# A change to a kernel

A Trainium2 kernel in raw Bass. Each change is traced through the code before it is run; then its result is given, and at the end why.

## The inputs

From the reference program:

~~~python
D_MODEL = 1024
BATCH = 1
SEQ = 512
DEPTH = 2
GRID_W = 64
CTX_LEN = 256
N_MIXERS = 2
CHUNK_A = 128
D_A = 2 * D_MODEL
GROUPS_A = 8
RET_HEADS = 4
RET_DK = D_MODEL // RET_HEADS
RET_DV = 2 * RET_DK
RET_CHUNK = 128
QK_W = RET_HEADS * RET_DK
V_W = RET_HEADS * RET_DV
B_IN_W = 2 * QK_W + 3 * V_W
ROPE_BASE = 10000.0
D_FF = 4 * D_MODEL
LN_EPS = 1e-5
DN_ALPHA = (2 * DEPTH) ** 0.25
DN_BETA = (8 * DEPTH) ** -0.25
N_A_LAYERS = (DEPTH + 1) // 2
N_B_LAYERS = DEPTH // 2
kernel_name = 'hybrid_gmlp_retention_deepnorm_dit'
_drawn_inputs = setup_inputs
def setup_inputs(seed: int = 0) -> dict:
    key = jax.random.key(seed)
    ks = jax.random.split(key, 26)
    f32 = jnp.float32
    def nrm(k, shape, scale=1.0):
        return jax.random.normal(k, shape, f32) * scale
    h_idx = jnp.arange(RET_HEADS, dtype=f32)
    decay_base = -(5.0 + h_idx) * jnp.log(2.0)
    return {
        'x': nrm(ks[0], (BATCH, SEQ, D_MODEL)),
        'c': nrm(ks[1], (BATCH, D_MODEL)),
        'ctx': nrm(ks[2], (BATCH, CTX_LEN, D_MODEL)),
        'c_ctx': nrm(ks[3], (D_MODEL,)),
        'ada_w': nrm(ks[4], (DEPTH, D_MODEL, 6 * D_MODEL), D_MODEL ** -0.5),
        'ada_b': nrm(ks[5], (DEPTH, 6 * D_MODEL), 0.02),
        'ln1_g': 1.0 + nrm(ks[6], (DEPTH, D_MODEL), 0.02),
        'ln1_b': nrm(ks[7], (DEPTH, D_MODEL), 0.02),
        'ln2_g': 1.0 + nrm(ks[8], (DEPTH, D_MODEL), 0.02),
        'ln2_b': nrm(ks[9], (DEPTH, D_MODEL), 0.02),
        'ffn_w1': nrm(ks[10], (DEPTH, D_MODEL, D_FF), D_MODEL ** -0.5),
        'ffn_w2': nrm(ks[11], (DEPTH, D_FF, D_MODEL), D_FF ** -0.5 * DN_BETA),
        'a_w_in': nrm(ks[12], (N_A_LAYERS, D_MODEL, 2 * D_A), D_MODEL ** -0.5),
        'a_b_in': nrm(ks[13], (N_A_LAYERS, 2 * D_A), 0.02),
        'a_ln_g': 1.0 + nrm(ks[14], (N_A_LAYERS, D_A), 0.02),
        'a_ln_b': nrm(ks[15], (N_A_LAYERS, D_A), 0.02),
        'a_w_s': nrm(ks[16], (N_A_LAYERS, GROUPS_A, CHUNK_A, CHUNK_A), CHUNK_A ** -0.5),
        'a_b_s': 1.0 + nrm(ks[17], (N_A_LAYERS, GROUPS_A, CHUNK_A), 0.02),
        'a_w_out': nrm(ks[18], (N_A_LAYERS, D_A, D_MODEL), D_A ** -0.5 * DN_BETA),
        'b_w_in': nrm(ks[19], (N_B_LAYERS, D_MODEL, B_IN_W), D_MODEL ** -0.5),
        'b_decay': jnp.broadcast_to(decay_base, (N_B_LAYERS, 2, RET_HEADS)) + nrm(ks[20], (N_B_LAYERS, 2, RET_HEADS), 0.05),
        'b_w_out': nrm(ks[21], (N_B_LAYERS, V_W, D_MODEL), V_W ** -0.5 * DN_BETA),
    }
def setup_inputs(seed=0):
    import zlib
    import numpy as np
    out = dict(_drawn_inputs(seed))
    spreads = {}
    factors = {'a_b_in': 8.0, 'a_ln_g': 8.0, 'a_ln_b': 8.0, 'a_b_s': 8.0}
    for name, (base, spread) in spreads.items():
        noise = np.random.default_rng([zlib.crc32(name.encode()), seed]).standard_normal(out[name].shape)
        drawn = base * np.exp(spread * noise) if base else spread * noise
        out[name] = jnp.asarray(drawn.astype(out[name].dtype))
    for name, factor in factors.items():
        out[name] = (out[name] * factor).astype(out[name].dtype)
    return out
~~~

## The kernel

This version passes the check below. Parts that the changes do not touch are left out, as marked.

~~~python
import math
from contextlib import ExitStack
import concourse.bass as bass
from concourse import mybir
F32 = mybir.dt.float32
F32R = mybir.dt.float32r
ACT = mybir.ActivationFunctionType
ALU = mybir.AluOpType
P = 128
D = 1024
KC = D // P
LAT, CTX = 4, 2
TILES0 = LAT + CTX
TOK0 = TILES0 * P
TOKL = LAT * P
# ... lines 16 to 20 left out
CH = 4
PIECES_A = 2048 // 512
PIECES_F = 4096 // 512
UNIT = 1024
RAW, SPL = 4, 2
SLOTS_M0, SLOTS_M1 = 8, 4
WIDE_M0, WIDE_M1 = 1024, 6 * D // (4096 // 512)
def _down(tiles, unit):
    out = []
    for half in range(2):
# ... lines 31 to 44 stand in the diff
    return [(f"rows{group}", rows, "A") if n == KC - 1 else (f"mod{group}.{n}", None, None) for n in units]
def _tokens(name, tiles, unit):
    return [(f"unit{unit + q}", None, None) for q in range(3)] + [(f"{name}{t}", t, {"v": "D"}.get(name, "A"))
# ... lines 48 to 64 stand in the diff
_V0 += _mod(2, range(4, 8), 6) + [(f"v{t}", t, "D") for t in range(3, 6)] + [("cols2", 7, "D")]
_V = [("unit0", None, None)] + _mod(0, range(2)) + [("unit1", None, None)] + _mod(0, range(2, 4))
_V += [("unit2", None, None)] + _mod(0, range(4, 8), 6) + [(f"v{t}", t, "D") for t in range(6)] + [("cols0", 7, "D")]
_GMLP = []
# ... lines 69 to 71 left out
_FFN0 = _UP0[0] + _mod(0, range(3)) + _UP0[1] + _mod(0, range(3, 6)) + _UP0[2] + _mod(0, range(6, 8), 4) + _UP0[3]
_FFN0 += [("cols0", 5, "D")]
_FFN1 = [(f"up{c}.0", 4 + c, "A") for c in range(CH)]
_HEAD = [("q0", 4, "D"), ("q1", 5, "D"), ("k0", 6, "D"), ("kc0", 2, "D"), ("k1", 7, "D"), ("kc1", 3, "D")]
# ... lines 76 to 80 left out
PHASES = [
    ("v0", 1, _V0, dict(units=4, stage=2 * KC, full=2 * KC, mods=3)),
# ... lines 83 to 101 stand in the diff
ORDER = [p[0] for p in PHASES]
TRIPS = {p[0]: p[1] for p in PHASES}
STEPS = {p[0]: p[2] for p in PHASES}
PER = {}
for _n, _t, _s, _k in PHASES:
    PER[_n] = dict(step=len(_s), A=sum(s[2] == "A" for s in _s), D=sum(s[2] == "D" for s in _s), units=0, mods=0,
                   stage=0, full=0, add=0)
    PER[_n].update(_k)
BASE = {}
_sum = dict.fromkeys(PER["v"], 0)
for _n in ORDER:
    BASE[_n] = dict(_sum)
# ... lines 114 to 116 left out
def count(kind, phase, i, j):
    return i * PER[phase][kind] + (BASE[phase][kind] + j + 1)
def before(kind, phase, i=0):
    return i * PER[phase][kind] + BASE[phase][kind]
def step_of(phase, i, label):
    return count("step", phase, i, [s[0] for s in STEPS[phase]].index(label))
def drained(phase, i, label):
    steps = STEPS[phase]
    at = [s[0] for s in steps].index(label)
    who = steps[at][2]
    mine = [s[0] for s in steps if s[2] == who]
    if phase in ("heads", "headz"):
        for order in (("kc0", "kc1", "k0", "k1"), ("y2", "ob0")):
            if label in order:
                first = min(mine.index(x) for x in order)
                return who, count(who, phase, i, first + order.index(label))
    return who, count(who, phase, i, mine.index(label))
# ... lines 134 to 137 left out
    at = [s[0] for s in steps].index(label)
    bank = steps[at][1]
# ... lines 140 to 155 left out
def build(nc, w_units, mod0_units, mod1_units, xT_d, x_d, ctx_d, cols_d, cvec_d, wsT_d, bs_d, bv_d, ln_d, decay_d, dist_d, rope_d,
          small_d, out_d):
    keep = ExitStack()
    with keep:
# ... lines 160 to 163 left out
        hT_hi = sb("hT_hi", [P, KC, TOK0], F32R)
        hT_lo = sb("hT_lo", [P, KC, TOK0], F32R)
# ... lines 166 to 170 left out
        stage = sb("stage", [P, 2, 512])
        rbuf = sb("rbuf", [P, 2, 512])
# ... lines 173 to 201 left out
        act_hi0 = sb("act_hi0", [P, CH, TOK0], F32R, layer0)
        act_lo0 = sb("act_lo0", [P, CH, TOK0], F32R, layer0)
# ... lines 204 to 214 left out
        xw0_hi = sb("xw0_hi", [P, 3, UNIT], F32R, in_ffn0)
        xw0_lo = sb("xw0_lo", [P, 3, UNIT], F32R, in_ffn0)
# ... lines 217 to 226 left out
        act_hi1 = pa_hi[:, 0:CH * 512].rearrange("p (c t) -> p c t", c=CH)
        act_lo1 = pa_lo[:, 0:CH * 512].rearrange("p (c t) -> p c t", c=CH)
# ... lines 229 to 243 left out
        xw1_hi = sb("xw1_hi", [P, 3, UNIT], F32R, layer1)
        xw1_lo = sb("xw1_lo", [P, 3, UNIT], F32R, layer1)
        layer1.close()
        bank = [keep.enter_context(nc.psum_tensor(f"bank{b}", [P, 512], F32)) for b in range(8)]
# ... lines 248 to 260 left out
        lo_done = sem("lo_done")
        pe_step = sem("pe_step")
        act_drain = sem("act_drain")
        dve_drain = sem("dve_drain")
        stage_full = sem("stage_full")
        stage_hi = sem("stage_hi")
        stage_lo = sem("stage_lo")
# ... lines 268 to 270 left out
        rows_out = sem("rows_out")
# ... lines 272 to 299 left out
        COLS = {"ln0a": (colS, colB), "ln0b": (colS, colB), "ln1a": (colS1, colB1)}
# ... lines 301 to 306 left out
            return gate_lat if t < LAT else gate_ctx
# ... lines 308 to 319 stand in the diff
            return before("mods", phase, i) + (g - (BASE["ffn0"]["mods"] if phase in ("ffn0", "ffn0z") else 0))
# ... lines 321 to 335 left out
        UNIT_END = {
# ... lines 337 to 341 left out
            "heads": ["q0", "q1", "kc0", "kc1", "unit4", "unit5", "unit6", f"v{TILES0 - 1}", "unit8", "unit9",
                      "unit10", f"gf{LAT - 1}", "unit12", "unit13", "unit14", f"gb{LAT - 1}", "unit16",
                      f"down0.{LAT - 1}", "unit18", f"down1.{LAT - 1}"],
# ... lines 345 to 350 stand in the diff
            def weights(u, i=0, per=0):
                if u >= RAW:
                    sp.wait_ge(lo_done, i * per + (u - RAW + 1))
                sp.dma_start(raw[:, u % RAW, :], w_units[i * per + u]).then_inc(w_in[u % RAW], 16)
# ... lines 355 to 364 left out
            def store_gate(r, layer, part, groups):
                for v in range(groups):
                    sp.dma_start(rows_d[r, v, :].rearrange("(j p) -> p j", p=P),
                                 modc[:, layer, 8 * part:8 * part + 8, v], allow_slow_non_contiguous=True)                        .then_inc(rows_out, 16)
# ... lines 369 to 399 left out
            for k in range(4):
                weights(4 + k)
                for n in (2 * k, 2 * k + 1):
# ... lines 403 to 408 stand in the diff
                    for n in (2 * k, 2 * k + 1):
# ... lines 410 to 413 left out
            sp.wait_ge(pe_step, step_of("v", 2, "rows0"))
            sp.dma_start(wsT[:, :, :], wsT_d).then_inc(const_in, 16)
# ... lines 416 to 424 stand in the diff
                    weights(at + RAW + k, i, 8)
            at = BASE["ffn0"]["units"]
            for u in range(at - RAW, at):
                weights(u)
            sp.wait_ge(pe_step, step_of("gmlpz", 0, "s3.1"))
            load_lnbc(lnbc0, 0)
            for n in range(SLOTS_M1):
# ... lines 432 to 437 stand in the diff
                for k in range(8):
# ... lines 439 to 452 left out
            sp.wait_ge(dve_drain, drained("ffn0z", 0, f"down1.{LAT - 1}")[1])
            load_gate(2, 1)
            def weights_from(first, n):
                with nc.sync.Fori(0, n // RAW) as i:
                    for k in range(RAW):
# ... lines 458 to 464 stand in the diff
            weights(at)
            weights(at + 1)
            sp.wait_ge(dve_drain, drained("headz", 0, "down1.0")[1])
# ... lines 468 to 481 left out
        def _(pe):
            def free(phase, i, label):
                for who, value in occupants(phase, i, label):
                    pe.wait_ge(DRAIN[who], value)
            def mm3(out, s_hi, s_lo, m_hi, m_lo, first, last):
                nc.tensor.matmul(out, s_hi, m_hi, start=first, stop=False)
                nc.tensor.matmul(out, s_hi, m_lo, start=False, stop=False)
                return nc.tensor.matmul(out, s_lo, m_hi, start=False, stop=last)
# ... lines 490 to 526 left out
            def down(phase, i, k0, tiles, a_hi, a_lo, ready, late=None):
                for half in range(2):
                    for q in range(2):
# ... lines 530 to 532 left out
                        def part(t, kks):
                            for kk in kks:
                                c = 2 * q + kk
                                if half == 0:
                                    ready(c, t)
                                if c == 0:
                                    free(phase, i, f"down{half}.{t}")
                                tt = slice(t * P, (t + 1) * P)
                                n = slice(kk * 512, (kk + 1) * 512)
                                last = mm3(bank[t][:, :], a_hi[:, c, tt], a_lo[:, c, tt], hi[:, n],
                                           lo[:, n], c == 0, c == CH - 1)
                            return last
# ... lines 545 to 560 left out
                        elif half == 0 and q == 1:
                            for t in range(tiles):
                                part(t, [0])
                            for t in range(tiles):
                                part(t, [1]).then_inc(pe_step, 1)
                        else:
                            for t in range(tiles):
                                last = part(t, [0, 1])
                                if q == 1:
# ... lines 570 to 576 stand in the diff
                    k = k0 + 2 * half + q
                    if k not in seen:
                        seen.add(k)
                        pe.wait_ge(lo_done, before("units", phase) + (k + 1))
                    hi, lo = halves_of(phase, k)
# ... lines 582 to 601 left out
                for n, t in enumerate(order):
                    if t >= LAT:
# ... lines 604 to 613 stand in the diff
            def mods(phase, i, g, units, rows):
# ... lines 615 to 636 left out
            def ln(phase, g, kcs):
                t0, t1 = LN_GROUPS[phase][g]
                if g == 0:
                    pe.wait_ge(xn_ready, XN_BASE[phase] + (t1 - t0))
                else:
# ... lines 642 to 648 stand in the diff
                                                   res(t)[:, kc * P:(kc + 1) * P], ident[:, :])
                    last.then_inc(pe_step, 1)
# ... lines 651 to 661 left out
            def part(g, units):
                return lambda: mods("v0", 0, g, units, 6)
# ... lines 664 to 669 left out
                def part(units):
                    return lambda: mods("v", i, 0, units, 6)
# ... lines 672 to 679 left out
            for p in range(PIECES_A):
# ... lines 681 to 693 left out
                def ready(c, t):
                    if t in (0, 3):
                        pe.wait_ge(stage_lo, count("stage", phase, i, 2 * c + t // 3))
# ... lines 697 to 704 stand in the diff
                    feature_unit(phase, p, c, [(f"up{c}.0", 0, HALF0), (f"up{c}.1", HALF0, TOK0)],
# ... lines 706 to 709 left out
                def ready(c, t):
                    if t in (0, 3):
                        pe.wait_ge(stage_lo, count("stage", phase, p, 2 * c + t // 3))
# ... lines 713 to 724 stand in the diff
                             ln_between("ln0b") if fresh else None)
# ... lines 726 to 750 left out
                def transpose_y(t):
                    free(phase, h, f"y{t}")
                    pe.wait_ge(y_step, n * 8 + (LAT + LAT - t))
                    for j in range(CH):
                        last = nc.tensor.transpose(bank[4 + t][:, j * P:(j + 1) * P], y[:, t, j * P:(j + 1) * P],
                                                   ident[:, :])
                    last.then_inc(pe_step, 1)
# ... lines 758 to 770 left out
                def ready(c, t):
                    if c is None:
                        transpose_y(0)
                    if c == 0:
                        pe.wait_ge(*named(drained(phase, h, f"y{t}")))
# ... lines 776 to 804 stand in the diff
                for c in range(2 if first else 0, CH):
                    feature_unit(phase, p, c, [(f"up{c}.0", 0, TOKL)])
# ... lines 807 to 818 stand in the diff
        def _(act):
            def split_hi(phase, i, k, used):
                if isinstance(i, int) and count("units", phase, i, k) > TOTAL["units"]:
                    return
                s, value = unit_in(phase, i, k)
                act.wait_ge(w_in[s], value)
                if used is not None:
                    act.wait_ge(pe_step, used)
                nc.scalar.activation(halves_of(phase, k)[0], raw[:, s, :], ACT.Copy).then_inc(hi_done, 1)
            def stage_split(phase, i, j, out, width):
                q = BASE[phase]["stage"] + j
                src = stage[:, q % 2, 0:width]
                if len(out.shape) == 3:
                    src = src.rearrange("p (a b) -> p a b", a=out.shape[1])
                nc.scalar.activation(out, src, ACT.Copy).then_inc(stage_hi, 1)
            def used_unit(phase, i, k):
                return step_of(phase, i, UNIT_END[phase][k])
            def mod_rows(phase, i, g, out, b, used):
                act.wait_ge(pe_step, step_of(phase, i, f"rows{g}"))
# ... lines 838 to 847 stand in the diff
            def ln(phase, last_phase, next_phase):
                for n, t in enumerate(LN_ORDER[phase][:LN_ACT[phase]]):
# ... lines 850 to 859 stand in the diff
                    v, w = (0 if t0 < LAT else 1), (t1 - t0) * P
                    for kc in range(0, KC, 2):
# ... lines 862 to 868 stand in the diff
                                             bias=shift[:, kc, v:v + 1], scale=scale[:, kc, v:v + 1])\
                            .then_inc(act_drain, 1)
                        b, at = ln_at(phase, g, odd)
# ... lines 872 to 878 stand in the diff
            act.wait_ge(cvec_in, 16)
# ... lines 880 to 924 left out
            for p in range(PIECES_A):
                phase, i = ("gmlp", p) if p < PIECES_A - 1 else ("gmlpz", 0)
                begin = before("step", phase, i)
                for c in range(CH):
# ... lines 929 to 936 left out
                    for g in range(2):
                        j = 2 * c + g
                        act.wait_ge(stage_full, count("full", phase, i, j))
# ... lines 940 to 942 left out
                else:
# ... lines 944 to 957 stand in the diff
                        j = groups * c + g
                        q = BASE[phase]["stage"] + j
                        act.wait_ge(pe_step, step_of(phase, i, f"up{c}.{g}"))
                        act.wait_ge(stage_full, before("full", phase, i) + (j - 1))
                        b = bank[6 + g] if groups == 2 else bank[4 + c]
                        nc.scalar.activation(rbuf[:, q % 2, 0:width], b[:, 0:width], ACT.Relu).then_inc(act_drain, 1)
                    for g in range(groups):
                        j = groups * c + g
                        act.wait_ge(stage_full, count("full", phase, i, j))
# ... lines 967 to 973 stand in the diff
                ffn("ffn0", p, 2, HALF0, act_hi0)
# ... lines 975 to 977 left out
            def head(phase, i, h):
# ... lines 979 to 1028 left out
                if phase == "heads":
                    split_hi(phase, i, 17, used_unit(phase, i, 15))
# ... lines 1031 to 1036 stand in the diff
                    nc.scalar.activation(gs[:, t, :], bank[t][:, :], ACT.Silu).then_inc(act_drain, 1)
                for t in reversed(range(LAT)):
                    act.wait_ge(pe_step, step_of(phase, i, f"y{t}"))
# ... lines 1040 to 1044 left out
                        split_hi(phase, i, k, used_unit(phase, i, k - 2))
            with nc.scalar.Fori(0, HEADS - 1) as h:
# ... lines 1047 to 1054 stand in the diff
        def _(dve):
            tt = nc.vector.tensor_tensor
            ts = nc.vector.tensor_scalar
            stt = nc.vector.scalar_tensor_tensor
            def f32(ap):
                return ap.bitcast(F32)
            def split_lo(phase, i, k):
                if isinstance(i, int) and count("units", phase, i, k) > TOTAL["units"]:
                    return
                dve.wait_ge(hi_done, count("units", phase, i, k))
                s, _ = unit_in(phase, i, k)
                hi, lo = halves_of(phase, k)
                tt(lo, raw[:, s, :], f32(hi), ALU.subtract).then_inc(lo_done, 1)
# ... lines 1068 to 1113 left out
            def normalise(phase, t, ready):
                dve.wait_ge(rstd_ready, BASE_STAT[phase] + t + 1)
                ts(res(t), res(t), mv[:, t, 0:1], rstd[:, t:t + 1], ALU.subtract, ALU.mult).then_inc(ready, 1)
            def negative_bias(phase, n):
                if n < LN_ACT[phase]:
                    t = LN_ORDER[phase][n]
# ... lines 1120 to 1147 stand in the diff
                e = BASE[phase]["add"] + half * tiles + t
                dve.wait_ge(pe_step, step_of(phase, i, f"down{half}.{t}"))
                if not (isinstance(i, int) and e + i * PER[phase]["add"] < 2):
                    dve.wait_ge(res_added, count("add", phase, i, half * tiles + t) - 2)
# ... lines 1152 to 1176 left out
            def second_half(phase, n, ln_phase):
                t = LN_ORDER[ln_phase][n]
                dve.wait_ge(res_added, before("add", phase) + 2 * n + 2)
                statistics([res(t)[:, 512:1024]], t, BASE_STAT[ln_phase] + n, 1)
            def normalise(ln_phase, n):
# ... lines 1182 to 1202 stand in the diff
                order = LN_ORDER["ln1b"]
# ... lines 1204 to 1207 left out
                def shift(t, c):
# ... lines 1209 to 1317 left out
            for p in range(PIECES_A):
# ... lines 1319 to 1344 left out
                    down(phase, i, CH, TILES0, lambda: normalise_v(p + 1))
# ... lines 1346 to 1359 stand in the diff
                        j = groups * c + g
                        q = BASE[phase]["stage"] + j
                        st = stage_slot(phase, i, j, width)
                        dve.wait_ge(act_drain, drained(phase, i, f"up{c}.{g}")[1])
# ... lines 1364 to 1368 left out
                if phase == "ffn0":
# ... lines 1370 to 1376 stand in the diff
            dve.wait_ge(gate_in, 64)
            with nc.vector.Fori(0, PIECES_F - 1) as p:
                ffn("ffn0", p, 2, HALF0, act_hi0, act_lo0, TILES0)
            dve.wait_ge(dve_drain, before("D", "ffn0z"))
# ... lines 1381 to 1389 stand in the diff
            dve.wait_ge(dec_in, 32)
            dve.wait_ge(lg_dve, 6)
            def head(phase, i, h):
                def rotate(r, a, b, scale, j, at_q):
                    t1, t2 = bank[a[1]][:, :], bank[b[1]][:, :]
# ... lines 1395 to 1459 left out
                split_lo(phase, i, 17)
# ... lines 1461 to 1466 stand in the diff
                       f32(act_hi1[:, :, t * P:(t + 1) * P]), ALU.subtract).then_inc(dve_drain, 1)
# ... lines 1468 to 1485 left out
                if phase == "heads":
                    down(phase, i, 16, LAT)
                    split_lo(phase, i, 21)
# ... lines 1489 to 1499 stand in the diff
        @block.gpsimd
        def _(pool):
# ... lines 1502 to 1513 left out
                    pool.wait_ge(res_added, count("add", phase, i, j) - 2 * tiles)
                r = res(t)[:, half * 512:(half + 1) * 512]
                gt(r, r, gy[:, e % 2, :], ALU.add).then_inc(res_added, 1)
            def add(phase, i, tiles):
                for half in range(2):
                    for t in range(tiles):
                        add_one(phase, i, half, t, tiles)
# ... lines 1521 to 1534 left out
            def ln(phase, k, lnbc, tiles):
                pool.wait_ge(lnbc_scaled, k + 1)
                pool.wait_ge(stage_lo, before("stage", phase) + 2 * KC)
                for t in range(tiles):
                    for h in range(2):
                        c = slice(h * 512, (h + 1) * 512)
                        gt(res(t)[:, c], res(t)[:, c], lnbc[:, 0, c], ALU.mult).then_inc(res_mul, 1)
                        pool.wait_ge(res_mul, 2 * (BASE_RES[phase] - TILES0 + t) + h + 1)
                        last = gt(res(t)[:, c], res(t)[:, c], lnbc[:, 1, c], ALU.add)
                    last.then_inc(res_base, 1)
# ... lines 1545 to 1573 left out
            pool.wait_ge(y_step, 8 * HEADS)
# ... lines 1575 to 1581 stand in the diff
    import numpy as _np
# ... lines 1583 to 1652 left out
~~~

## The check

Each version is built for the chip and then run in the instruction-level simulator with its race detector on. The run must end, and the outputs must be finite and agree with the reference within bounds. A version can fail by a data race, a semaphore race, a deadlock, NaN or inf, wrong values, a read of memory that it has not written, or a refusal by the build. The simulator fills memory that was never written with NaN and refuses most reads of bytes that still belong to an earlier tile. The race detector takes semaphore waits and drains, with what follows from them, as order. Queue order serves between TensorE's matmuls and transposes, except in the row-tile case below; on another engine it does not order a compute instruction's write after an earlier compute instruction's read, whatever the distance. It also counts as data races, when nothing orders them, two engines on one PSUM bank and 32-partition quadrant, reads included; two matmuls from different row tiles of one tiling mode into one bank and quadrant; and two Pool instructions in which different Q7 cores both read or both write the same 16 partitions, the cores being counted from each operand's start partition. A wait on an engine's compute instruction covers its earlier compute instructions. Most reads of SBUF or PSUM bytes last written under another tensor's name are refused, padding included.

## Change 1, to the kernel above

~~~diff
--- before.py
+++ after.py
@@ -31,14 +31,19 @@
         out.append((f"unit{unit + 2 * half}", None, None))
         out += [(f"down{half}.{t}", t, "D") for t in range(tiles)]
     return out
-def _blocks(order, unit, half1, swept):
+def _blocks(order, unit, half1, swept, phase=None):
     out = []
+    early = [(f"ln0.{kc}", ln_at(phase, 0, kc)[0], "AD"[kc]) for kc in range(2)] if phase else []
     for n, t in enumerate(order):
         if n == swept:
             out.append((f"unit{unit}", None, None))
+        if t == order[-1] and len(order) > LAT:
+            out += early
         out.append((f"down0.{t}", t if t < LAT else half1[t] - 1, "D"))
         if t == order[-1]:
             out.append((f"unit{unit + 2}", None, None))
+            if len(order) == LAT:
+                out += early
         out.append((f"down1.{t}", half1[t], "D"))
     return out
 def _mod(group, units, rows=None):
@@ -48,17 +53,21 @@
                                                                   for t in range(tiles)]
 LN_GROUPS = {"ln0a": [(0, LAT), (LAT, TILES0)], "ln0b": [(0, LAT), (LAT, TILES0)], "ln1a": [(2, LAT), (0, 2)]}
 LN_ORDER = {"ln0a": list(range(TILES0)), "ln0b": list(range(TILES0)), "ln1a": [3, 2, 1, 0], "ln1b": [0, 1, 2, 3]}
-LN_ACT = {"ln0a": 4, "ln0b": 4, "ln1a": 3}
+LN_ACT = {"ln0a": 4, "ln0b": 4, "ln1a": 2}
+LAST_OF = {"ln0a": "gmlpz", "ln0b": "ffn0z", "ln1a": "headz"}
 LN_BANKS = {"ln0a": ([4, 5, 2, 3], [0, 1, 4, 5]), "ln0b": ([6, 7, 2, 3], [0, 1, 6, 7]),
             "ln1a": ([1, 2, 3, 7], [0, 6, 1, 2])}
 HALF1 = {"gmlpz": {0: 4, 1: 5, 2: 4, 3: 5, 4: 3, 5: 1}, "ffn0z": {0: 4, 1: 5, 2: 4, 3: 5, 4: 3, 5: 1},
          "headz": {3: 7, 2: 6, 1: 7, 0: 6}, "ffn1z": {0: 4, 1: 5, 2: 6, 3: 7}}
+def ln_in(phase, g, kc):
+    return LAST_OF[phase] if g == 0 and kc < 2 else phase
 def ln_at(phase, g, kc):
     t0, t1 = LN_GROUPS[phase][g]
     banks = LN_BANKS[phase][g]
     return (banks[kc % 4], 0) if t1 - t0 == 4 else (banks[kc // 2], kc % 2 * 2 * P)
 def _ln(phase):
-    return [(f"ln{g}.{kc}", ln_at(phase, g, kc)[0], "AD"[kc % 2]) for g in range(2) for kc in range(KC)]
+    return [(f"ln{g}.{kc}", ln_at(phase, g, kc)[0], "AD"[kc % 2]) for g in range(2) for kc in range(KC)
+            if (g, kc) not in ((0, 0), (0, 1))]
 _V0 = _mod(0, range(8), 6) + [("cols0", 7, "D")]
 _V0 += _mod(1, range(4)) + [("unit0", None, None)] + _mod(1, range(4, 8), 6) + [("cols1", 7, "D")]
 _V0 += [("unit1", None, None), ("unit2", None, None)] + _mod(2, range(4)) + [(f"v{t}", t, "D") for t in range(3)]
@@ -83,19 +92,20 @@
     ("v", 3, _V, dict(units=4, mods=1)),
     ("rowsum", 1, [("rs0", 4, "A"), ("rs1", 5, "A")], {}),
     ("gmlp", PIECES_A - 1, _GMLP + _down(TILES0, 4), dict(units=8, stage=2 * CH, full=2 * CH, add=2 * TILES0)),
-    ("gmlpz", 1, _GMLP + _blocks(LN_ORDER["ln0a"], 4, HALF1["gmlpz"], TILES0 - 1),
+    ("gmlpz", 1, _GMLP + _blocks(LN_ORDER["ln0a"], 4, HALF1["gmlpz"], TILES0 - 1, "ln0a"),
      dict(units=8, stage=2 * CH, full=2 * CH, add=2 * TILES0)),
     ("ln0a", 1, _ln("ln0a"), dict(stage=2 * KC)),
     ("ffn0", PIECES_F - 1, _FFN0 + _down(TILES0, 4), dict(units=8, stage=2 * CH, full=2 * CH, add=2 * TILES0,
                                                          mods=1)),
-    ("ffn0z", 1, _FFN0 + _blocks(LN_ORDER["ln0b"], 4, HALF1["ffn0z"], TILES0 - 1),
+    ("ffn0z", 1, _FFN0 + _blocks(LN_ORDER["ln0b"], 4, HALF1["ffn0z"], TILES0 - 1, "ln0b"),
      dict(units=8, stage=2 * CH, full=2 * CH, add=2 * TILES0, mods=1)),
     ("ln0b", 1, _ln("ln0b"), dict(stage=2 * KC)),
     ("heads", HEADS - 1, _HEAD + _down(LAT, 16), dict(units=20, stage=18, full=16, add=2 * LAT)),
-    ("headz", 1, _HEAD + _blocks(LN_ORDER["ln1a"], 16, HALF1["headz"], 1),
+    ("headz", 1, _HEAD + _blocks(LN_ORDER["ln1a"], 16, HALF1["headz"], 1, "ln1a"),
      dict(units=20, stage=18, full=16, add=2 * LAT)),
     ("ln1a", 1, _ln("ln1a"), dict(stage=2 * KC)),
-    ("ffn1", PIECES_F - 1, _FFN1 + _down(LAT, 4), dict(units=8, stage=CH, full=CH, add=2 * LAT)),
+    ("ffn1a", 1, _FFN1 + _down(LAT, 4), dict(units=8, stage=CH, full=CH, add=2 * LAT)),
+    ("ffn1", PIECES_F - 2, _FFN1 + _down(LAT, 4), dict(units=8, stage=CH, full=CH, add=2 * LAT)),
     ("ffn1z", 1, _FFN1 + _blocks(LN_ORDER["ln1b"], 4, HALF1["ffn1z"], 0), dict(units=8, stage=CH, full=CH, add=2 * LAT)),
     ("ln1b", 1, [], {}),
 ]
@@ -308,12 +318,14 @@
         def unit_in(phase, i, k):
             u = BASE[phase]["units"] + k
             return u % RAW, 16 * (u // RAW + 1) + i * (16 * PER[phase]["units"] // RAW)
-        XW = {"gmlpz": (xw0_hi, xw0_lo), "ffn0z": (xw0_hi, xw0_lo), "headz": (xw1_hi, xw1_lo), "ffn1z": (xw1_hi, xw1_lo)}
+        XW = {"gmlpz": (xw0_hi, xw0_lo), "ffn0z": (xw0_hi, xw0_lo), "headz": (xw1_hi, xw1_lo),
+              "ffn1a": (xw1_hi, xw1_lo), "ffn1z": (xw1_hi, xw1_lo)}
+        LAST = ("gmlpz", "ffn0z", "headz", "ffn1z")
         def halves_of(phase, k):
-            n = k - (PER[phase]["units"] - 3)
-            if phase in XW and 0 <= n < 3:
+            n = k - (2 if phase == "ffn1a" else PER[phase]["units"] - 3)
+            if phase in XW and 0 <= n < (2 if phase == "ffn1a" else 3):
                 return [x[:, n, :] for x in XW[phase]]
-            s = (BASE[phase]["units"] + k) % SPL
+            s = (BASE[phase]["units"] + k + sum(ORDER.index(z) < ORDER.index(phase) for z in LAST)) % SPL
             return w_hi[:, s, :], w_lo[:, s, :]
         MOD_UNITS = {0: (mod0, mod0_in, SLOTS_M0, WIDE_M0), 1: (mod1, mod1_in, SLOTS_M1, WIDE_M1)}
         def groups_before(phase, i, g):
@@ -345,6 +357,7 @@
         }
         for p, z in (("gmlp", "gmlpz"), ("ffn0", "ffn0z"), ("heads", "headz"), ("ffn1", "ffn1z")):
             UNIT_END[z] = UNIT_END[p][:-3]
+        UNIT_END["ffn1a"] = UNIT_END["ffn1"]
         block = keep.enter_context(nc.Block())
         @block.sync
         def _(sp):
@@ -403,6 +416,8 @@
                     mods0(3 * KC + n, mod_done("v0", 0, 2, n))
             sp.dma_start(res_lat[:, :, :], x_d.rearrange("(t p) d -> p t d", p=P)).then_inc(res_in, 16)
             sp.dma_start(res_ctx[:, :, :], ctx_d.rearrange("(t p) d -> p t d", p=P)).then_inc(res_in, 16)
+            sp.wait_ge(dve_drain, drained("v0", 0, "cols2")[1])
+            store_gate(0, 0, 2, 2)
             with nc.sync.Fori(0, 2) as i:
                 for k in range(4):
                     weights(8 + k, i, 4)
@@ -416,9 +431,8 @@
             sp.dma_start(bs[:, :, :], bs_d.partition_broadcast(P).rearrange("p (a b) -> p a b", a=8))\
                .then_inc(const_in, 16)
             sp.wait_ge(dve_drain, drained("v", 2, "cols0")[1])
-            store_gate(0, 0, 2, 2)
             store_gate(1, 0, 5, 2)
-            sp.wait_ge(rows_out, 64)
+            sp.wait_ge(rows_out, 32)
             load_gate(0, 2)
             with nc.sync.Fori(0, PIECES_A - 1) as i:
                 for k in range(8):
@@ -432,6 +446,7 @@
                 mods1(n)
                 weights(at + n)
             at += RAW
+            sp.wait_ge(rows_out, 64)
             sp.wait_ge(dve_drain, drained("gmlpz", 0, f"down1.{TILES0 - 1}")[1])
             load_gate(1, 2)
             def piece(phase, i, p, units):
@@ -458,7 +473,7 @@
                         weights(first + k, i, RAW)
                 for k in range(n // RAW * RAW, n):
                     weights(first + k)
-            at = BASE["ffn1"]["units"] + 2
+            at = BASE["ffn1a"]["units"] + 2
             weights_from(BASE["heads"]["units"] + RAW, at - BASE["heads"]["units"] - RAW)
             sp.wait_ge(pe_step, step_of("headz", 0, "ob0"))
             load_lnbc(lnbc1, 4)
@@ -570,7 +585,7 @@
                                     last.then_inc(pe_step, 1)
                             if q == 0:
                                 last.then_inc(pe_step, 1)
-            def down_blocks(phase, k0, order, a_hi, a_lo, ready, late=None):
+            def down_blocks(phase, k0, order, a_hi, a_lo, ready, ln_phase=None, late=None):
                 banks = dict((x[0], x[1]) for x in STEPS[phase])
                 seen = set()
                 def part(t, half, q):
@@ -604,10 +619,14 @@
                         last = part(t, 0, 0)
                         if t == order[-1]:
                             last.then_inc(pe_step, 1)
+                    if t == order[-1] and t >= LAT:
+                        ln(ln_phase, 0, (0, 1))
                     part(t, 0, 1).then_inc(pe_step, 1)
                     last = part(t, 1, 0)
                     if t == order[-1]:
                         last.then_inc(pe_step, 1)
+                        if t < LAT and ln_phase:
+                            ln(ln_phase, 0, (0, 1))
                     part(t, 1, 1).then_inc(pe_step, 1)
                     if late and n == 0:
                         part(final, 0, 0).then_inc(pe_step, 1)
@@ -642,7 +661,7 @@
                     pe.wait_ge(xn_ready, XN_BASE[phase] + LN_ACT[phase])
                     pe.wait_ge(xn_last, XL_BASE[phase] + len(LN_ORDER[phase]) - LN_ACT[phase])
                 for kc in kcs:
-                    free(phase, 0, f"ln{g}.{kc}")
+                    free(ln_in(phase, g, kc), 0, f"ln{g}.{kc}")
                     b, at = ln_at(phase, g, kc)
                     for t in range(t0, t1):
                         last = nc.tensor.transpose(bank[b][:, at + (t - t0) * P:at + (t - t0 + 1) * P],
@@ -697,8 +716,8 @@
                 if phase == "gmlp":
                     down(phase, i, CH, TILES0, act_hi0, act_lo0, ready)
                 else:
-                    down_blocks(phase, CH, LN_ORDER["ln0a"], act_hi0, act_lo0, ready)
-            ln("ln0a", 0, range(4))
+                    down_blocks(phase, CH, LN_ORDER["ln0a"], act_hi0, act_lo0, ready, "ln0a")
+            ln("ln0a", 0, range(2, 4))
             def ffn0(phase, p, first=False):
                 for c in range(CH):
                     fresh = first and c == 0
@@ -713,12 +732,12 @@
                 if phase == "ffn0":
                     down(phase, p, CH, TILES0, act_hi0, act_lo0, ready)
                 else:
-                    down_blocks(phase, CH, LN_ORDER["ln0b"], act_hi0, act_lo0, ready)
+                    down_blocks(phase, CH, LN_ORDER["ln0b"], act_hi0, act_lo0, ready, "ln0b")
             ffn0("ffn0", 0, True)
             with nc.tensor.Fori(1, PIECES_F - 1) as p:
                 ffn0("ffn0", p)
             ffn0("ffn0z", 0)
-            ln("ln0b", 0, range(4))
+            ln("ln0b", 0, range(2, 4))
             def head(phase, h, n):
                 fresh = n == 0
                 feature_unit(phase, h, 0, [("q0", 0, TOKL)], ("ln0b", TOKL) if fresh else None,
@@ -776,29 +795,31 @@
                 if phase == "heads":
                     down(phase, h, 16, LAT, act_hi1, act_lo1, ready, (3, 2, 1, 0))
                 else:
-                    down_blocks(phase, 16, LN_ORDER["ln1a"], act_hi1, act_lo1, ready, lambda: transpose_y(0))
+                    down_blocks(phase, 16, LN_ORDER["ln1a"], act_hi1, act_lo1, ready, "ln1a", lambda: transpose_y(0))
             for h in range(HEADS - 1):
                 head("heads", h, h)
             head("headz", 0, HEADS - 1)
-            ln("ln1a", 0, range(KC))
+            ln("ln1a", 0, range(2, KC))
             def first_units():
+                def part(g, k, kc):
+                    a, b = (x * P for x in LN_GROUPS["ln1a"][g])
+                    pe.wait_ge(stage_lo, before("stage", "ln1a") + KC * g + kc + 1)
+                    c = slice(kc * P, (kc + 1) * P)
+                    hi, lo = halves_of("ffn1a", k)
+                    return mm3(bank[4 + k][:, a:b], hi[:, c], lo[:, c], hT_hi[:, kc, a:b], hT_lo[:, kc, a:b],
+                               g == kc == 0, g == 1 and kc == KC - 1)
                 for k in range(2):
-                    pe.wait_ge(lo_done, before("units", "ffn1") + (k + 1))
-                for g, (t0, t1) in enumerate(LN_GROUPS["ln1a"]):
-                    a, b = t0 * P, t1 * P
+                    pe.wait_ge(lo_done, before("units", "ffn1a") + (k + 1))
+                    free("ffn1a", 0, f"up{k}.0")
+                for kc in range(KC):
+                    if kc == 4:
+                        ln("ln1a", 1, range(KC))
+                    part(0, 0, kc)
+                    part(0, 1, kc)
+                for k in range(2):
                     for kc in range(KC):
-                        if (g, kc) == (0, 4):
-                            ln("ln1a", 1, range(KC))
-                        pe.wait_ge(stage_lo, before("stage", "ln1a") + KC * g + kc + 1)
-                        c = slice(kc * P, (kc + 1) * P)
-                        for k in range(2):
-                            if g == kc == 0:
-                                free("ffn1", 0, f"up{k}.0")
-                            hi, lo = halves_of("ffn1", k)
-                            last = mm3(bank[4 + k][:, a:b], hi[:, c], lo[:, c], hT_hi[:, kc, a:b], hT_lo[:, kc, a:b],
-                                       g == kc == 0, g == 1 and kc == KC - 1)
-                            if (g, kc) == (1, KC - 1):
-                                last.then_inc(pe_step, 1)
+                        last = part(1, k, kc)
+                    last.then_inc(pe_step, 1)
             def ffn1(phase, p, first=False):
                 if first:
                     first_units()
@@ -807,12 +828,12 @@
                 def ready(c, t):
                     if t == 0:
                         pe.wait_ge(stage_lo, count("stage", phase, p, c))
-                if phase == "ffn1":
+                if phase != "ffn1z":
                     down(phase, p, CH, LAT, act_hi1, act_lo1, ready)
                 else:
                     down_blocks(phase, CH, LN_ORDER["ln1b"], act_hi1, act_lo1, ready)
-            ffn1("ffn1", 0, True)
-            with nc.tensor.Fori(1, PIECES_F - 1) as p:
+            ffn1("ffn1a", 0, True)
+            with nc.tensor.Fori(0, PIECES_F - 2) as p:
                 ffn1("ffn1", p)
             ffn1("ffn1z", 0)
         @block.scalar
@@ -838,10 +859,6 @@
                 if used is not None:
                     act.wait_ge(pe_step, used)
                 nc.scalar.activation(out, bank[b][:, 0:out.shape[1]], ACT.Copy).then_inc(act_drain, 1)
-            def next_splits(phase, next_phase):
-                k0 = PER[phase]["units"] - 4
-                split_hi(next_phase, 0, 0, used_unit(phase, 0, k0))
-                split_hi(next_phase, 0, 1, used_unit(phase, 0, k0 - 1))
             def scale_lnbc(k, lnbc):
                 act.wait_ge(lnbc_in, 32 * (k + 1))
                 nc.scalar.activation(lnbc[:, :, :], lnbc[:, :, :], ACT.Copy, scale=ALPHA).then_inc(lnbc_scaled, 1)
@@ -850,10 +867,8 @@
                     act.wait_ge(nbias_ready, NB_BASE[phase] + n + 1)
                     nc.scalar.activation(res(t), res(t), ACT.Identity, bias=nbias[:, n:n + 1], scale=rstd[:, t:t + 1])\
                         .then_inc(xn_ready, 1)
-                    if last_phase == "headz" and n == 0:
-                        next_splits(last_phase, next_phase)
-                if last_phase != "headz":
-                    next_splits(last_phase, next_phase)
+                    if n == (0 if last_phase == "headz" else LN_ACT[phase] - 1):
+                        split_hi(next_phase, 0, 1, used_unit(last_phase, 0, PER[last_phase]["units"] - 4))
                 act.wait_ge(col_ready, COL_READY[phase])
                 scale, shift = COLS[phase]
                 for g, (t0, t1) in enumerate(LN_GROUPS[phase]):
@@ -862,7 +877,7 @@
                         m = (KC * g + kc) // 2
                         q = BASE[phase]["stage"] + 2 * m
                         odd = kc + 1
-                        act.wait_ge(pe_step, step_of(phase, 0, f"ln{g}.{odd}"))
+                        act.wait_ge(pe_step, step_of(ln_in(phase, g, odd), 0, f"ln{g}.{odd}"))
                         act.wait_ge(stage_lo, q - 3 if m >= 2 else BASE[phase]["stage"])
                         b, at = ln_at(phase, g, kc)
                         nc.scalar.activation(stage[:, m % 2, 0:w], bank[b][:, at:at + w], ACT.Identity,
@@ -872,7 +887,7 @@
                         nc.scalar.activation(hT_hi[:, odd, t0 * P:t1 * P], bank[b][:, at:at + w], ACT.Identity,
                                              bias=shift[:, odd, v:v + 1], scale=scale[:, odd, v:v + 1])\
                             .then_inc(stage_hi, 1)
-                        act.wait_ge(act_drain, drained(phase, 0, f"ln{g}.{kc}")[1])
+                        act.wait_ge(act_drain, drained(ln_in(phase, g, kc), 0, f"ln{g}.{kc}")[1])
                         nc.scalar.activation(hT_hi[:, kc, t0 * P:t1 * P], stage[:, m % 2, 0:w], ACT.Copy)\
                             .then_inc(stage_hi, 1)
                 act.wait_ge(stage_lo, BASE[phase]["stage"] + 2 * KC)
@@ -944,14 +959,18 @@
                     act.wait_ge(gm_step, CH * PIECES_A)
                     for k in range(CH + 1, 2 * CH):
                         split_hi(phase, i, k, step_of(phase, i, "s3.1"))
+                    split_hi("ffn0", 0, 0, used_unit(phase, i, CH - 1))
             scale_lnbc(0, lnbc0)
             ln("ln0a", "gmlpz", "ffn0")
             def ffn(phase, i, groups, width, a_hi):
                 begin = before("step", phase, i)
                 for c in range(CH):
-                    if c:
+                    if phase == "ffn1a" and c == 0:
+                        split_hi(phase, i, 2, step_of("headz", 0, "down0.0"))
+                        split_hi(phase, i, 3, step_of("headz", 0, "unit18"))
+                    elif c and not (phase == "ffn1a" and c < 3):
                         split_hi(phase, i, c + 1, used_unit(phase, i, c - 1))
-                    if c == CH - 1 and phase in XW:
+                    if c == CH - 1 and phase in LAST:
                         for k in range(CH + 1, 2 * CH):
                             split_hi(phase, i, k, None)
                     for g in range(groups):
@@ -967,7 +986,9 @@
                         stage_split(phase, i, j, a_hi[:, c, g * width:(g + 1) * width], width)
                     if phase.startswith("ffn0") and c == 2:
                         mod_rows(phase, i, 0, rows1[:, :], 4, begin)
-                if phase not in XW:
+                if phase == "ffn0z":
+                    split_hi("heads", 0, 0, used_unit(phase, i, CH - 1))
+                if phase not in LAST:
                     down_splits(phase, i, CH)
                     split_hi(phase, i, 2 * CH + 1, used_unit(phase, i, 2 * CH - 1))
             with nc.scalar.Fori(0, PIECES_F - 1) as p:
@@ -1031,6 +1052,7 @@
                 else:
                     for k in range(17, 20):
                         split_hi(phase, i, k, None)
+                    split_hi("ffn1a", 0, 0, used_unit(phase, i, 15))
                 for t in range(LAT):
                     act.wait_ge(pe_step, step_of(phase, i, f"gb{t}"))
                     act.wait_ge(*[dve_drain, drained(phase, i, f"of{t}")[1]])
@@ -1047,8 +1069,9 @@
                 head("heads", h, h)
             head("headz", 0, HEADS - 1)
             scale_lnbc(2, lnbc1)
-            ln("ln1a", "headz", "ffn1")
-            with nc.scalar.Fori(0, PIECES_F - 1) as p:
+            ln("ln1a", "headz", "ffn1a")
+            ffn("ffn1a", 0, 1, TOKL, act_hi1)
+            with nc.scalar.Fori(0, PIECES_F - 2) as p:
                 ffn("ffn1", p, 1, TOKL, act_hi1)
             ffn("ffn1z", 0, 1, TOKL, act_hi1)
         @block.vector
@@ -1120,28 +1143,33 @@
                     dve.wait_ge(rstd_ready, BASE_STAT[phase] + n + 1)
                     ts(nbias[:, n:n + 1], mv[:, t, 0:1], rstd[:, t:t + 1], -1.0, ALU.mult, ALU.mult)\
                         .then_inc(nbias_ready, 1)
+            def ln_pair(phase, g, kc):
+                scale, shift = COLS[phase]
+                t0, t1 = LN_GROUPS[phase][g]
+                v, w = (0 if t0 < LAT else 1), (t1 - t0) * P
+                j, odd = KC * g + kc, kc + 1
+                q = BASE[phase]["stage"] + j
+                m = j // 2
+                part = rbuf[:, m % 2, 0:w]
+                hi = f32(hT_hi[:, odd, t0 * P:t1 * P])
+                dve.wait_ge(stage_hi, count("stage", phase, 0, j))
+                dve.wait_ge(stage_lo, q - 2 if m >= 2 else BASE[phase]["stage"])
+                b, at = ln_at(phase, g, odd)
+                stt(part, bank[b][:, at:at + w], scale[:, odd, v:v + 1], hi, ALU.mult, ALU.subtract)\
+                    .then_inc(dve_drain, 1)
+                dve.wait_ge(stage_hi, count("stage", phase, 0, j + 1))
+                src = stage[:, m % 2, 0:w]
+                tt(hT_lo[:, kc, t0 * P:t1 * P], src, f32(hT_hi[:, kc, t0 * P:t1 * P]), ALU.subtract)\
+                    .then_inc(stage_lo, 1)
+                dve.wait_ge(dve_drain, drained(ln_in(phase, g, odd), 0, f"ln{g}.{odd}")[1])
+                ts(hT_lo[:, odd, t0 * P:t1 * P], part, shift[:, odd, v:v + 1], None, ALU.add)\
+                    .then_inc(stage_lo, 1)
             def ln_split(phase, behind):
-                scale, shift = COLS[phase]
-                for g, (t0, t1) in enumerate(LN_GROUPS[phase]):
-                    v, w = (0 if t0 < LAT else 1), (t1 - t0) * P
+                for g in range(2):
                     for kc in range(0, KC, 2):
-                        j, odd = KC * g + kc, kc + 1
-                        q = BASE[phase]["stage"] + j
-                        m = j // 2
-                        part = rbuf[:, m % 2, 0:w]
-                        hi = f32(hT_hi[:, odd, t0 * P:t1 * P])
-                        dve.wait_ge(stage_hi, count("stage", phase, 0, j))
-                        dve.wait_ge(stage_lo, q - 2 if m >= 2 else BASE[phase]["stage"])
-                        b, at = ln_at(phase, g, odd)
-                        stt(part, bank[b][:, at:at + w], scale[:, odd, v:v + 1], hi, ALU.mult, ALU.subtract)\
-                            .then_inc(dve_drain, 1)
-                        dve.wait_ge(stage_hi, count("stage", phase, 0, j + 1))
-                        src = stage[:, m % 2, 0:w]
-                        tt(hT_lo[:, kc, t0 * P:t1 * P], src, f32(hT_hi[:, kc, t0 * P:t1 * P]), ALU.subtract)\
-                            .then_inc(stage_lo, 1)
-                        dve.wait_ge(dve_drain, drained(phase, 0, f"ln{g}.{odd}")[1])
-                        ts(hT_lo[:, odd, t0 * P:t1 * P], part, shift[:, odd, v:v + 1], None, ALU.add)\
-                            .then_inc(stage_lo, 1)
+                        m = (KC * g + kc) // 2
+                        if m:
+                            ln_pair(phase, g, kc)
                         if m in behind:
                             behind[m]()
             def drain(phase, i, half, t, tiles):
@@ -1182,21 +1210,23 @@
                 t = LN_ORDER[ln_phase][n]
                 dve.wait_ge(rstd_ready, BASE_STAT[ln_phase] + n + 1)
                 ts(res(t), res(t), mv[:, t, 0:1], rstd[:, t:t + 1], ALU.subtract, ALU.mult).then_inc(xn_last, 1)
-            def down_blocks(phase, ln_phase, before_last, next_phase):
+            def down_blocks(phase, ln_phase):
                 order = LN_ORDER[ln_phase]
                 drain_block(phase, 0, order)
                 drain_block(phase, 1, order)
                 for n in range(1, len(order)):
                     first_half(phase, n - 1, order)
+                    if order[n] == TILES0 - 1:
+                        ln_pair(ln_phase, 0, 0)
                     drain_block(phase, 2 * n, order)
                     second_half(phase, n - 1, ln_phase)
+                    if phase == "headz" and n == 1:
+                        split_lo("ffn1a", 0, 1)
                     negative_bias(ln_phase, n - 1)
-                    if n == before_last:
-                        split_lo(next_phase, 0, 0)
-                        if phase == "headz":
-                            split_lo(next_phase, 0, 1)
                     if n - 1 >= LN_ACT[ln_phase]:
                         normalise(ln_phase, n - 1)
+                    if phase == "headz" and n == LAT - 1:
+                        ln_pair(ln_phase, 0, 0)
                     drain_block(phase, 2 * n + 1, order)
                 first_half(phase, len(order) - 1, order)
             def final_blocks(phase):
@@ -1346,14 +1376,18 @@
                 else:
                     for k in range(CH + 1, 2 * CH):
                         split_lo(phase, i, k)
-                    down_blocks(phase, "ln0a", TILES0 - 1, "ffn0")
-            ln_split("ln0a", {0: lambda: second_half("gmlpz", 5, "ln0a"), 1: lambda: normalise("ln0a", 5),
+                    split_lo("ffn0", 0, 0)
+                    down_blocks(phase, "ln0a")
+            ln_split("ln0a", {1: lambda: second_half("gmlpz", 5, "ln0a"), 2: lambda: normalise("ln0a", 5),
                               3: lambda: split_lo("ffn0", 0, 1)})
             def ffn(phase, i, groups, width, a_hi, a_lo, tiles):
                 for c in range(CH):
-                    if c:
+                    if phase == "ffn1a" and c == 0:
+                        split_lo(phase, i, 2)
+                        split_lo(phase, i, 3)
+                    elif c and not (phase == "ffn1a" and c < 3):
                         split_lo(phase, i, c + 1)
-                    if c == CH - 1 and phase in XW:
+                    if c == CH - 1 and phase in LAST:
                         for k in range(CH + 1, 2 * CH):
                             split_lo(phase, i, k)
                     for g in range(groups):
@@ -1370,7 +1404,9 @@
                     mod_columns(phase, i, 0, 5, 3, *mods_of(i, 1, i * 6, 6))
                 if phase == "ffn0z":
                     mod_columns(phase, i, 0, 5, 3, *mods_of(i, 1, 6 * (PIECES_F - 1), 6))
-                if phase not in XW:
+                if phase == "ffn0z":
+                    split_lo("heads", 0, 0)
+                if phase not in LAST:
                     down(phase, i, CH, tiles)
                     split_lo(phase, i, 2 * CH + 1)
             dve.wait_ge(act_drain, before("A", "ffn0"))
@@ -1381,9 +1417,9 @@
             columns("ln0b", 1, 0, 1, 2)
             columns("ln1a", 1, 3, 4, 4)
             ffn("ffn0z", 0, 2, HALF0, act_hi0, act_lo0, TILES0)
-            down_blocks("ffn0z", "ln0b", TILES0 - 1, "heads")
-            ln_split("ln0b", {0: lambda: second_half("ffn0z", 5, "ln0b"), 1: lambda: normalise("ln0b", 5),
-                              2: lambda: split_lo("heads", 0, 1)})
+            down_blocks("ffn0z", "ln0b")
+            ln_split("ln0b", {1: lambda: second_half("ffn0z", 5, "ln0b"), 2: lambda: normalise("ln0b", 5),
+                              3: lambda: split_lo("heads", 0, 1)})
             dve.wait_ge(act_drain, before("A", "heads"))
             dve.wait_ge(gate_in, 80)
             dve.wait_ge(rope_in, 16)
@@ -1461,6 +1497,7 @@
                 if phase == "headz":
                     split_lo(phase, i, 18)
                     split_lo(phase, i, 19)
+                    split_lo("ffn1a", 0, 0)
                 def y_low(t):
                     dve.wait_ge(psum_hi, h * 10 + (TILES0 + LAT - t))
                     tt(act_lo1[:, :, t * P:(t + 1) * P], bank[4 + t][:, :].rearrange("p (a b) -> p a b", a=CH),
@@ -1489,11 +1526,12 @@
             with nc.vector.Fori(0, HEADS - 1) as h:
                 head("heads", h, h)
             head("headz", 0, HEADS - 1)
-            down_blocks("headz", "ln1a", 2, "ffn1")
+            down_blocks("headz", "ln1a")
             ln_split("ln1a", {0: lambda: second_half("headz", 3, "ln1a"), 1: lambda: normalise("ln1a", 3)})
-            dve.wait_ge(act_drain, before("A", "ffn1"))
+            dve.wait_ge(act_drain, before("A", "ffn1a"))
             dve.wait_ge(gate_in, 96)
-            with nc.vector.Fori(0, PIECES_F - 1) as p:
+            ffn("ffn1a", 0, 1, TOKL, act_hi1, act_lo1, LAT)
+            with nc.vector.Fori(0, PIECES_F - 2) as p:
                 ffn("ffn1", p, 1, TOKL, act_hi1, act_lo1, LAT)
             ffn("ffn1z", 0, 1, TOKL, act_hi1, act_lo1, LAT)
             final_blocks("ffn1z")
@@ -1575,7 +1613,8 @@
             add_blocks("headz", "ln1a", 2 * LAT)
             ln("ln1a", 2, lnbc1, LAT)
             pool.wait_ge(res_base, BASE_RES["ln1b"])
-            with nc.gpsimd.Fori(0, PIECES_F - 1) as p:
+            add("ffn1a", 0, LAT)
+            with nc.gpsimd.Fori(0, PIECES_F - 2) as p:
                 add("ffn1", p, LAT)
             add_blocks("ffn1z", "ln1b", 2 * LAT - 1)
 def kernel(**inputs):
~~~

### Trace

1. The hunks in order.
- `_blocks` gains early `ln0.0`/`ln0.1` steps. `LN_ACT["ln1a"]` goes from 3 to 2; `LAST_OF` and `ln_in` are new, and `_ln` drops the two moved steps.
- `PHASES`: `ffn1` splits into `ffn1a` (1 trip) and `ffn1` (`PIECES_F - 2`).
- `XW`, `LAST`, `halves_of`: `ffn1a` units 2 and 3 go to `xw1`; the slot parity of `w_hi`/`w_lo` shifts after each LAST phase.
- `UNIT_END["ffn1a"]` is added.
- SP: `store_gate(0, 0, 2, 2)` moves before the `v` loop; the `rows_out` wait becomes 32, with a wait for 64 after the gmlp phases.
- PE: `down_blocks` issues two transposes early; `first_units` is reordered; `ffn1a` is called apart.
- ACT and DVE: the first splits of the next phase move; `ln_pair` moves the first pair forward.
- Pool: `add("ffn1a")`.

2. Do the shifted weight slots collide? Phase bases are even here: 8 units per piece, 20 per head. `gmlpz` units 0 to 4 take slots 0,1,0,1,0, relative to its base parity, and 5 to 7 take `xw0`. `ffn0` has shift 1: unit 0 takes slot 1, last read by unit 3. Its split has `used_unit(phase, i, CH - 1)`, unit 3. Unit 1 takes slot 0, last read by unit 4; its split uses `PER - 4` = 4. Both match.

3. The same for `headz` to `ffn1a`. `headz` has shift 2, so unit 15 is in slot 1 and unit 16 in slot 0. `ffn1a` has shift 3: unit 0 takes slot 1 and waits for unit 15, unit 1 takes slot 0 and waits for unit 16. Units 2 and 3 take `xw1` halves 0 and 1, last read by `headz` units 17 and 18. Unit 17 ends with half 0 of the last tile, `down0.0`; unit 18 ends at step `unit18`. Those are exactly the two values passed to `split_hi`. `ffn1a` unit 4 takes slot 1 after unit 0, and is gated by unit 2's use, which is later. Closed.

4. Does the early transpose deadlock? For `headz` the order is 3,2,1,0. PE wants `XN_BASE + (t1 - t0)` = base + 2. ACT normalises n=0 and n=1 (tiles 3, 2), needing `negative_bias` n=1. DVE issues it in iteration n=2, before `drain_block` 5, so it needs only earlier drains. PE meanwhile has finished `down1.1`, and comes to the `ln` inside tile 0. DVE's `ln_pair` in iteration n=3 comes after `drain_block` 6 (`down0.0`), whose step PE issues before the transposes. `drain_block` 7 follows. ACT's split of unit 1 waits only for `headz` unit 16, which ends before the transposes. The order is consistent.

5. For ln0a, PE waits for 4 normalised tiles before `down0.5`. DVE runs iteration n=4 (`negative_bias` 3), then at n=5 `first_half(4)`, and `ln_pair` before `drain_block(10)` = `down0.5`. The step order has `early` before `down0.5`, and PE calls `ln(ln_phase, 0, (0, 1))` before `part(t, 0, 1)`. ACT's split of unit 1 waits for `unit4`, which is raised by `part(t, 0, 0)` just before. No cycle.

6. Do the early transposes share a bank with a reader? `ln_pair` waits for `stage_hi` count j, which is ACT's second bank read, and that wait covers ACT's first; DVE then reads the odd half. PE gates the writes with `free(ln_in(phase, g, kc), ...)`. `occupants` is left out in part, so this rests on the step list, which holds the moved labels under the same phase that `ln_in` names. ACT and DVE look drains up through `ln_in` too.

7. `first_units`: group 0 for both units in banks 4 and 5, then group 1 per unit. The `start` flag is set only at g = kc = 0, once per bank. Group 1's columns 0 to 255 find clear bits and overwrite. Under the Trainium skill's PSUM page a matmul without `first_mm` overwrites where the bit is clear, and `start` cleared the whole bank. Sound. `ln("ln1a", 1, range(KC))` uses banks 0,6,1,2, away from 4 and 5.

8. The gate rows. `store_gate` issues one DMA per `v in range(groups)`, each `.then_inc(rows_out, 16)`. Two calls give four DMAs: row 0 brings `rows_out` to 32, row 1 to 64. Before the change both were followed by `sp.wait_ge(rows_out, 64)`, the full total of all in flight. That total is now split.

9. SP order after the change:
- wait for `cols2`, then `store_gate(0, 0, 2, 2)`: two DMAs, +32.
- the `v` weights loop, the `rows0` wait, the constant loads.
- wait for `cols0` of v trip 2, then `store_gate(1, 0, 5, 2)`: two more DMAs, +32.
- `sp.wait_ge(rows_out, 32)`, then `load_gate(0, 2)`.
Between the two stores no printed line waits on `rows_out`. Does any wait in between imply the first pair has landed? `pe_step`, `dve_drain` and the `lo_done` that `weights` waits on follow from TensorE, VectorE and ScalarE work on weights and `modc`; whether the later loads behind them cover the first pair is left open here, and no consumer of `rows_d[0]` stands before `load_gate`.

10. Unless they do, four DMAs may be in flight on one semaphore at the wait for 32. The Trainium skill's DMA page says completion is not FIFO per issuing engine, and that with two DMAs in flight sharing one semaphore a lower threshold can be met by the later one's increments. In that case the value 32 can be reached by row 1's pair, or a mix of shares, while row 0's pair is unfinished. In that case `load_gate(0, 2)` reads `rows_d[0]` with nothing that orders its writes before it. Placement on one SP queue does not help by itself: the same page says that does not order them.

11. Is the later `sp.wait_ge(rows_out, 64)` sound? It is the whole total and stands before `load_gate(1, 2)`. It comes too late for the wait at 32. The source side: part 2 was formerly read after the last `v` trip, now after `cols2` of `v0`; group 2 has its columns made there by name, which fits part 2.

12. Other places: Pool's `add("ffn1a", 0, LAT)` takes one trip and `ffn1` six, with `PER` equal; totals agree with 8 pieces including `ffn1z`. PE, ACT and DVE all use `Fori(0, PIECES_F - 2)`. Nothing further.

13. Weighing: slots, early steps and counts close. The wait for 32 on `rows_out` can likely be met by different increments, as a matter of structure, whatever the timing that the simulator picks. An unordered read of `rows_d[0]` would follow from it, but the ambiguous wait would stand first. The forecast is a semaphore race at `sp.wait_ge(rows_out, 32)`.

Verdict before the run: it fails with a semaphore race (chance of passing: 13 in 100).

### Result

The version deadlocked.

~~~text
DeadlockException: Deadlock detected!
simulate(): machine quiescent with 20 timeline(s) still parked — deadlock:
  Core 0: DVE waits for ACT, ACT waits for DVE.
  The program has branches, so an instruction said to be still to come may never run.
  Core 0: DVE is stuck at I-12311 (TensorTensor, kernel.py:1090): hi_done (Sem128) is 193 and must be >= 194. ACT I-9716 (Activation, kernel.py:848) would add 1, but 
~~~

## Trying a fix

DVE line 1090 needs `hi_done` 194 and finds 193. The phases before `ffn1a` hold 192 units, so 194 is its unit 1: `split_lo("ffn1a", 0, 1)`, which the change put before `negative_bias(ln_phase, n - 1)` at n = 1. ACT line 848 would add the increment, but the message is cut there. In ACT's `ln`, `split_hi(next_phase, 0, 1, ...)` follows the n = 0 normalisation, which waits for `nbias_ready` from exactly that `negative_bias`. Each engine waits for the other. The bias must come first; moving DVE's split keeps ACT's early one. Separately, steps 8 to 10 of the trace leave open whether the wait for 32 on `rows_out` has both pairs in flight. Waiting before the second `store_gate` removes that doubt.

~~~diff
--- before.py
+++ after.py
@@ -432,6 +432,6 @@
                .then_inc(const_in, 16)
             sp.wait_ge(dve_drain, drained("v", 2, "cols0")[1])
+            sp.wait_ge(rows_out, 32)
             store_gate(1, 0, 5, 2)
-            sp.wait_ge(rows_out, 32)
             load_gate(0, 2)
             with nc.sync.Fori(0, PIECES_A - 1) as i:
@@ -1221,7 +1221,7 @@
                     drain_block(phase, 2 * n, order)
                     second_half(phase, n - 1, ln_phase)
+                    negative_bias(ln_phase, n - 1)
                     if phase == "headz" and n == 1:
                         split_lo("ffn1a", 0, 1)
-                    negative_bias(ln_phase, n - 1)
                     if n - 1 >= LN_ACT[ln_phase]:
                         normalise(ln_phase, n - 1)
~~~

After the swap DVE raises `nbias_ready`, ACT normalises tile 3 and waits for `unit16`, which PE issues before `down0.2`, already drained by then. So `hi_done` reaches 194. The unit order stays 0, 1, 2, 3, and no count changes. The row 1 increments now follow the wait for 32. The remaining risk lies in the parts of `ln1a` and `ffn1a` that never ran, above all left-out SP loads and `occupants`; they weigh less than the closed cycle. Chance of passing: 77 in 100.

The patched version passed the check.

The run confirms that the deadlock is gone; the patched version was not run on a chip. Issuing `negative_bias` first cures the cycle and keeps ACT's early split. By the code the `rows_out` hunk has the wait for 32 stand before the row 1 stores are issued. No other place to mend shows in the printed lines.

## Why change 1 failed

The rule that decides is in the code: each engine meets its waits in program order, so a wait holds back every increment behind it on that queue. The Trainium skill's PSUM page says that the ScalarE and VectorE queues are strict FIFO, so a chip would hang too (not run).

Before the change, DVE split both units at `n == before_last`, which was 2. `negative_bias` for the first tile had then been issued at `n == 1`.

The trace in hindsight. Step 4 went wrong. It said that "ACT's split of unit 1 waits only for `headz` unit 16". It tested the bias of `n=1` and did not place the new line `split_lo("ffn1a", 0, 1)` in DVE's order. Its "so it needs only earlier drains" is false for the same reason: on DVE's queue that bias stands behind the new split. It also took ACT's `used` argument for the whole wait, although the split follows the `nbias_ready` wait on the same queue. Reading the two loops side by side, DVE's at `n == 1` and ACT's at `n == 0`, shows the cycle. Step 13's "slots, early steps and counts close" was false too, since it rested on step 4's "The order is consistent".

Steps 8 to 10 rest on there being no wait on `rows_out` between the two stores, and on the Trainium skill's DMA page, which warns about DMAs in flight sharing a semaphore; they did not follow the `lo_done` waits in `weights` back to the loads that SP issued after row 0's stores, so they do not show that row 0's pair is still in flight. That `load_gate(0, 2)` reads row 0 is taken from its arguments, since its body is left out. The verdict of a semaphore race was still not the result: the run ended in a deadlock. On a chip this version was not run.

To carry over. When a split or other cross-engine handoff is moved within in-order queues, list every wait ahead of it on the producing engine, not only its own, and check that none of those waits needs, directly or through another engine, an increment that the consuming engine issues only after it blocks on the handoff.
